# A change to a kernel

A Trainium2 kernel in raw Bass for eight cores. Each change is traced through the code before it is run; then its result is given, and at the end why.

## The inputs

From the reference program:

~~~python
D_MODEL = 1024
BATCH = 1
SEQ = 1024
DEPTH = 1
CHUNK = 64
RMS_EPS = 1e-6
LN_EPS = 1e-5
D_FF = 2816
DN_HEADS = 8
DN_DK = 128
DN_DV = 128
DN_CONV = 4
DN_QK = DN_HEADS * DN_DK
DN_V = DN_HEADS * DN_DV
GM_GROUPS = 8
GM_WIDTH = 1024
GM_CH = GM_WIDTH // GM_GROUPS
GM_CHUNK = 128
D_IN = 2 * DN_QK + 2 * DN_V + 2 * DN_HEADS + 2 * GM_WIDTH + 2 * D_MODEL
kernel_name = "hybrid_deltanet_gmlp_macaron"
_drawn_inputs = setup_inputs
def setup_inputs(seed: int = 0) -> dict:
    key = jax.random.key(seed)
    ks = iter(jax.random.split(key, 32))
    f32 = jnp.float32
    def dense(shape, fan_in):
        return jax.random.normal(next(ks), shape, f32) * (fan_in ** -0.5)
    def gain(shape):
        return 1.0 + 0.05 * jax.random.normal(next(ks), shape, f32)
    L = DEPTH
    x = jax.random.normal(next(ks), (BATCH, SEQ, D_MODEL), f32)
    ffn1_norm_w = gain((L, D_MODEL))
    ffn1_w_gate = dense((L, D_MODEL, D_FF), D_MODEL)
    ffn1_w_up = dense((L, D_MODEL, D_FF), D_MODEL)
    ffn1_w_down = dense((L, D_FF, D_MODEL), D_FF)
    mix_norm_w = gain((L, D_MODEL))
    w_in = dense((L, D_MODEL, D_IN), D_MODEL)
    dn_conv_w = dense((L, DN_CONV, 2 * DN_QK + DN_V), DN_CONV)
    dn_a_log = jnp.log(jax.random.uniform(next(ks), (L, DN_HEADS), f32, 1.0, 16.0))
    dt = jnp.exp(jax.random.uniform(next(ks), (L, DN_HEADS), f32, np.log(1e-3), np.log(1e-1)))
    dn_dt_bias = dt + jnp.log(-jnp.expm1(-dt))
    dn_out_norm_w = gain((L, DN_DV))
    dn_w_o = dense((L, DN_V, D_MODEL), DN_V)
    sgu_norm_w = gain((L, GM_WIDTH))
    sgu_norm_b = 0.02 * jax.random.normal(next(ks), (L, GM_WIDTH), f32)
    sgu_w_s = 0.5 * dense((L, GM_GROUPS, GM_CHUNK, GM_CHUNK), GM_CHUNK)
    sgu_b = gain((L, GM_GROUPS, GM_CHUNK))
    gmlp_w_o = dense((L, GM_WIDTH, D_MODEL), GM_WIDTH)
    w_out = dense((L, D_MODEL, D_MODEL), D_MODEL)
    ffn2_norm_w = gain((L, D_MODEL))
    ffn2_w_gate = dense((L, D_MODEL, D_FF), D_MODEL)
    ffn2_w_up = dense((L, D_MODEL, D_FF), D_MODEL)
    ffn2_w_down = dense((L, D_FF, D_MODEL), D_FF)
    final_norm_w = gain((D_MODEL,))
    return {"x": x, "ffn1_norm_w": ffn1_norm_w, "ffn1_w_gate": ffn1_w_gate, "ffn1_w_up": ffn1_w_up,
            "ffn1_w_down": ffn1_w_down, "mix_norm_w": mix_norm_w, "w_in": w_in, "dn_conv_w": dn_conv_w,
            "dn_a_log": dn_a_log, "dn_dt_bias": dn_dt_bias, "dn_out_norm_w": dn_out_norm_w,
            "dn_w_o": dn_w_o, "sgu_norm_w": sgu_norm_w, "sgu_norm_b": sgu_norm_b, "sgu_w_s": sgu_w_s,
            "sgu_b": sgu_b, "gmlp_w_o": gmlp_w_o, "w_out": w_out, "ffn2_norm_w": ffn2_norm_w,
            "ffn2_w_gate": ffn2_w_gate, "ffn2_w_up": ffn2_w_up, "ffn2_w_down": ffn2_w_down,
            "final_norm_w": final_norm_w}
def setup_inputs(seed=0):
    import zlib
    import numpy as np
    out = dict(_drawn_inputs(seed))
    spreads = {}
    factors = {'dn_out_norm_w': 3.534,
     'sgu_norm_w': 8.0,
     'sgu_norm_b': 32.94,
     'sgu_b': 3.664,
     'ffn2_norm_w': 3.222}
    for name, (base, spread) in spreads.items():
        noise = np.random.default_rng([zlib.crc32(name.encode()), seed]).standard_normal(out[name].shape)
        drawn = base * np.exp(spread * noise) if base else spread * noise
        out[name] = __import__('jax').numpy.asarray(drawn.astype(out[name].dtype))
    for name, factor in factors.items():
        out[name] = (out[name] * factor).astype(out[name].dtype)
    return out
~~~

## The kernel

This version passes the check below. Parts that the changes do not touch are left out, as marked.

~~~python
import concourse.bass as bass
import numpy as np
from concourse import mybir
from contextlib import ExitStack
P = 128
CORES = 8
SEQ = 1024
OWN = SEQ // CORES
HALVES = 2
HALF = SEQ // HALVES
D = 1024
DT = D // P
# ... lines 13 to 16 left out
TAPS = 4
C = 128
NCH = HALF // C
HG = 4
# ... lines 21 to 23 left out
BLK = 512
NB = D // BLK
KPS = 2
GU2 = FF // (BLK // 2)
OWN0 = HALF - OWN
GM_CHUNK_BLOCK = 64
LATE = 3
# ... lines 31 to 36 stand in the diff
STAGES = ("G", "tk", "kk", "KS") + tuple(f"{n}{l}" for l in range(1, 5) for n in ("xp", "up")) + (
    "x5", "u5", "x6", "u6", "TR", "Kv")
SLOW = {"kk": 2, "KS": 2, "TR": 2, "Kv": 2}
CHUNK_WEIGHTS = (1.3, 1, 1, 0.8)
class Unit:
    def __init__(self, kind, p, i, g, u, slots, kts):
        self.kind, self.p, self.i, self.g, self.u, self.slots, self.kts = kind, p, i, g, u, slots, kts
class Plan:
    def __init__(self):
        self.units, self.kts, self.at = [], [], {}
    def unit(self, kind, p=0, i=0, g=0, kts=()):
# ... lines 48 to 53 left out
def make_plan():
    plan = Plan()
# ... lines 56 to 67 left out
        for kind, after in (("abT", 1), ("cum", 2)) + ((("xs", 1), ("xd", 3)) if p == 0 else ()):
            names.insert(names.index(("v", after + 1)), (kind, 0))
        kv.append([plan.unit(k, p, h, 0, [DT] if k in ("k", "v", "ab") else []) for k, h in names])
    mid = []
    def blocks(out, kind, n, slots=DT // KPS):
# ... lines 73 to 90 left out
    for kind, n, s in (("ya", NB, DT // KPS), ("wo", NB, DT // KPS), ("gu2", GU2, DT // KPS), ("dn2", NB, FT // KPS)):
# ... lines 92 to 96 left out
def spread_over(pieces, chunks, stages, chunk_weights):
    places = [(c, s) for c in chunks for s in STAGES]
    weights = [w * stages.get(s[:2], 1) for w in chunk_weights for s in STAGES]
    out, done, took, reached = {}, 0, 0.0, 0.0
    scale = sum(map(cost, pieces)) / sum(weights)
# ... lines 102 to 109 left out
def build(nc, x, vec, cst, w_gate1, w_up1, w_down1, w_q, w_k, w_v, w_ba, w_mix, w_yb, w_ya, w_out, w_gu2, w_dn2,
# ... lines 111 to 113 left out
    AX = mybir.AxisListType
    plan, ffn, kv, mid, tail = make_plan()
    fill = spread_over([(u, 0) for u in ffn[1]], range(NCH), {}, [1] * NCH)
    fill.update(spread_over(mid[:-KEPT], range(NCH, 2 * NCH), SLOW, CHUNK_WEIGHTS))
    U, kept = plan.at, mid[-KEPT:]
    first_mid, first_tail = mid[0][0].slots[0], tail[0][0].slots[0]
    ctx = ExitStack()
    with ctx:
        KB = 1024
        here = [(nc.sbuf_base + 63) // 64 * 64]
# ... lines 124 to 127 left out
        def tile(name, shape, dt, at):
            return nc.alloc_sbuf_tensor_at(name, shape, dt, offset=at)
        def new(name, shape, dt=f32):
            return tile(name, shape, dt, region(int(np.prod(shape[1:])) * 4))
        XH_AT, XL_AT, HH_AT, HL_AT, H_AT, K_AT, V_AT = (region(16 * KB) for _ in range(7))
        half = [P, DT, HALF]
        xh, xl = tile("xh", half, f32r, XH_AT), tile("xl", half, f32r, XL_AT)
        hh, hl = tile("hh", half, f32r, HH_AT), tile("hl", half, f32r, HL_AT)
        h = tile("h", half, f32, H_AT)
        kf, vf = tile("kf", half, f32, K_AT), tile("vf", half, f32, V_AT)
        DN_AT = here[0]
        dn = {(n, g): new(f"dn_{n}{g}", [P, HG, w]) for n, w in (
            ("S", P), ("TT", P), ("Tf", 2 * B32), ("X", P), ("D", P), ("AT", P), ("Ktm", P), ("V", P), ("NT", P),
            ("TTc", B32), ("Tc", B32), ("Xc", B32), ("X6", 2 * B32)) for g in range(2)}
        DN_SIZE = here[0] - DN_AT
# ... lines 143 to 148 stand in the diff
        def tail_tile(name, dt):
            e_at[0] += 4 * KB
            assert e_at[0] <= DN_AT + DN_SIZE
            return tile(name, [P, DT * P], dt, e_at[0] - 4 * KB)
        raws += [tail_tile(f"w_raw{s}", f32) for s in range(RAW_RING, RAW_RING + 2)]
        raws += [tile(f"w_raw{RAW_RING + 2 + j}", [P, DT * P], f32, at) for j, at in enumerate(
# ... lines 155 to 174 stand in the diff
        vecs, ident, upper, ones = new("vecs", [P, V_ALL]), new("ident", [P, P]), new("upper", [P, P]), new("ones", [P, P])
        lnb, la, ngb, eg, kd, gl = (new(n, [P, NCH * HEADS]) for n in ("lnb", "la", "ngb", "eg", "kd", "gl"))
        dn_w = new("dn_w", [P, P])
        halo = new("halo", [P, 2 * HEADS, 4])
        col = [new(f"col{n}", [P, 8]) for n in range(6)]
        st, bnst, consts, a_rate = new("st", [P, 16]), new("bnst", [P, 16]), new("consts", [P, 8]), new("a_rate", [P, 8])
# ... lines 181 to 187 left out
        ab_z, ab_y, ab_t = (over(n, (k, 0), [P, HALF]) for n, k in (("ab_z", "X"), ("ab_y", "D"), ("ab_t", "AT")))
        conv_late = tile("conv_late", [P, HALF + 8], f32, GATE_AT)
        sq, conv_in = over("sq", ("AT", 1), [P, HALF]), over("conv_in", ("Ktm", 0), [P, HALF + 8])
        own = [P, D]
        qf = tile("qf", [P, HEADS, OWN], f32, HH_AT)
        gv, gu, go = (tile(n, own, f32, HH_AT + 4 * KB * (j + 1)) for j, n in enumerate(("gv", "gu", "go")))
# ... lines 194 to 200 stand in the diff
        on, h2 = (tile(n, own, f32, V_AT + 4 * KB * j) for j, n in ((2, "on"), (3, "h2")))
        h3, y_out = tile("h3", own, f32, HH_AT + 8 * KB), tile("y_out", own, f32, HL_AT)
        sq2 = tile("sq2", own, f32, HL_AT + 8 * KB)
        hh2, hl2 = tile("hh2", [P, FT, OWN], f32r, XH_AT), tile("hl2", [P, FT, OWN], f32r, XL_AT)
        sg2 = [tile(f"sg2_{n}", [P, BLK // 2], f32, XH_AT + 12 * KB + KB * n) for n in range(2)]
        hid = [tile(f"hid{n}", [P, BLK // 2], f32, XH_AT + 14 * KB + KB * n) for n in range(2)]
        NACC = 4
        acc = [ctx.enter_context(nc.psum_tensor(f"acc{s}", [P, HALF], f32)) for s in range(NACC)]
        aux = [ctx.enter_context(nc.psum_tensor(f"aux{s}", [P, HALF], f32)) for s in range(4)]
        bank = {(g, n): aux[2 * g + n][:, :].rearrange("p (h i) -> p h i", h=HG) for g in range(2) for n in range(2)}
        bankc = {(g, n): aux[2 * g + n][:, 0:HG * B32].rearrange("p (h i) -> p h i", h=HG) for g in range(2) for n in range(2)}
        bank64 = {(g, n): aux[2 * g + n][:, 0:HG * 2 * B32].rearrange("p (h i) -> p h i", h=HG)
                  for g in range(2) for n in range(2)}
        bankt = {g: aux[2 * g][:, HALF // 2:HALF // 2 + HG * B32].rearrange("p (h i) -> p h i", h=HG) for g in range(2)}
# ... lines 215 to 221 stand in the diff
        setup, delta_zero, pad, masks_r = sem("setup"), sem("delta_zero"), sem("pad"), sem("masks_r")
        carrier, out_sem = sem("carrier"), sem("out_sem")
        nm = {n: sem(f"norm_{n}") for n in ("hi", "ready", "sq", "zero", "added", "sums", "root", "inv", "diag", "bc", "rstd")}
        ff = {n: sem(f"ffn_{n}") for n in ("gate", "silu", "up", "prod", "hi", "ready", "down")}
        cv = {n: sem(f"conv_{n}") for n in ("in", "step", "done", "silu")}
        l2 = {n: sem(f"l2_{n}") for n in ("sq", "sum", "ln", "inv", "used")}
        ab = {n: sem(f"ab_{n}") for n in ("z", "act", "dve", "cols", "gv", "gact")}
        ds = {n: sem(f"dn_{n}") for n in (
# ... lines 230 to 241 stand in the diff
                if u.kind in ("k", "v"):
                    conv_index[u] = len(conv_index)
        for u, _s in mid:
            if u.kind in ("v", "q"):
                conv_index[u] = len(conv_index)
        PROJ = ("gv", "gu", "go", "ga", "gb")
# ... lines 248 to 253 left out
        def bank_read(u):
# ... lines 255 to 261 left out
            if u in conv_index:
                return cv["done"], conv_index[u] + 1
            if k in ("ab", "abT", "cum"):
                return {"ab": (ab["z"], u.p + 1), "abT": (ab["cols"], 2 * u.p + 2), "cum": (ab["gact"], 3 * u.p + 3)}[k]
            if k in ("xs", "xd"):
                return nm["root" if k == "xs" else "rstd"], 3
            if k in PROJ:
# ... lines 269 to 275 stand in the diff
            return 2 * c + g + 1
        def bc_mid(t, n):
            return t.unsqueeze(1).to_broadcast([P, n, t.shape[-1]])
# ... lines 279 to 286 left out
        def heads(g):
            return slice(HG * g, HG * g + HG)
        def own_chunk(c):
            return slice((c % NCH) * C, (c % NCH) * C + C)
        LAST = 2 * NCH - 1
        lane = slice(LANE_A, LANE_A + HEADS)
# ... lines 293 to 301 stand in the diff
                return acc_done, u.u + 1
            return w_used, sum(t < len(v.slots) - 1 for v, t in plan.kts[:n + 1])
        def evacuated(p, u):
            if u.kind == "k" and u.i < 2:
                return []
            return [U["k", p, 0, 0], U["k", p, 1, 0], u] if u.kind == "ab" else [u]
# ... lines 308 to 328 left out
        def slot_width(n):
            u, s = plan.kts[n]
            if u.kind == "ab":
                return DT * AB
            return u.kts[s] * (P if u.kts[s] != KPS else BLK)
        block = ctx.enter_context(nc.Block())
        @block.sync
        def _(sp):
            sp.dma_start(vecs[:, :], vec).then_inc(vec_in, 16)
            for k in range(DT):
                sp.dma_start(h[:, k, :], x[0, k]).then_inc(x_in[0][k], 16)
# ... lines 340 to 348 stand in the diff
                    elif b < RAW_RING + 4:
                        sp.wait_ge(pr["mix_read"], NB)
                    elif b == RAW_RING + 4:
# ... lines 352 to 358 stand in the diff
        @block.gpsimd
        def _(pool):
            nc.gpsimd.memset(ones[:, :], 1.0).then_inc(setup, 1)
            for n, v in enumerate((RMS_EPS, LN_EPS, L2_EPS, -0.5 * float(np.log(P)), 1.0)):
                nc.gpsimd.memset(consts[:, n:n + 1], v).then_inc(setup, 1)
# ... lines 364 to 373 left out
            for n in filter(by_pool, range(len(plan.kts))):
                u = plan.kts[n][0]
                if u is U["ab", 0, 0, 0]:
                    pool.wait_ge(nm["ready"], 2 * DT)
                    pool.wait_ge(nm["sq"], 2 * DT)
# ... lines 379 to 394 stand in the diff
                    nc.gpsimd.memset(total[:, :], 0.0).then_inc(nm["zero"], 1)
                    pool.wait_ge(nm["zero"], 3)
                if u.p == 0 and u.kind == "k" and u.i >= HEADS // 2:
                    for k in (2 * u.i - HEADS, 2 * u.i - HEADS + 1):
                        pool.wait_ge(x_in[1][k // (DT // 2)], 16)
                        pool.wait_ge(nm["added"], 2 * DT + k)
# ... lines 401 to 406 stand in the diff
            done = [0]
# ... lines 408 to 419 stand in the diff
                if k:
                    act.wait_ge(nm["added"], DT * i + k)
                A(sq[:, :], h[:, k, :], ACT.Square).then_inc(nm["sq"], 1)
            def root(i, source, ready=None):
                act.wait_ge(*(ready or (nm["sums"], (i + 1) // 2 + 1)))
                A(col[i][:, 0:NCH], source[:, 0:NCH], ACT.Sqrt, bias=consts[:, 0:1], scale=1.0 / D).then_inc(nm["root"], 1)
            def broadcast(i, source, ready=None):
                act.wait_ge(*(ready or (nm["bc"], (i + 1) // 2 + 1)))
                A(rstd[i % 2][:, :], source[:, :], ACT.Copy).then_inc(nm["rstd"], 1)
# ... lines 429 to 462 left out
            def kv_pieces(p):
                for u in kv[p]:
# ... lines 465 to 489 left out
                    for w in evacuated(p, u):
# ... lines 491 to 494 left out
                        A(t, t, ACT.Silu).then_inc(cv["silu"], 1)
                        if w.kind == "k" and w.i < HG:
                            l2_square(p * HEADS + w.i, kf[:, w.i, :], w)
                    if u.kind == "k" and u.i >= HG + 2:
                        l2_square(p * HEADS + u.i - 2, kf[:, u.i - 2, :], U["k", p, u.i - 2, 0])
                    if at == ("k", 3):
                        beta_decay(p)
                    if at == ("k", 5):
# ... lines 503 to 508 stand in the diff
                    if s == "G":
                        act.wait_ge(ds["G"], dv(c, g))
                        if c:
# ... lines 512 to 514 left out
                        last.then_inc(ds["D"], 1)
# ... lines 516 to 542 left out
            def mid_piece(u, s):
# ... lines 544 to 549 left out
                if u.kind in PROJ:
# ... lines 551 to 553 left out
                    A(dst[:, o], acc[u.u % NACC][:, :], f, scale=rc).then_inc(pr["act"], 1)
                elif u.kind == "v":
                    act.wait_ge(cv["done"], conv_index[u] + 1)
                    A(vf[:, u.i, :], vf[:, u.i, :], ACT.Silu).then_inc(cv["silu"], 1)
                elif u.kind == "q" and u.i % HG == HG - 1:
                    b = u.i // HG
                    t = qf[:, heads(b), :].rearrange("p h i -> p (h i)")
# ... lines 561 to 567 stand in the diff
                        act.wait_ge(acc_done, U["qs", 0, b, 0].u + 1)
                        A(t[:, :], t[:, :], ACT.Ln, bias=consts[:, 2:3]).then_inc(l2["ln"], 1)
                    for b in range(NB):
                        t = acc[U["qs", 0, b, 0].u % NACC]
                        act.wait_ge(l2["ln"], L2_Q + b + 1)
                        A(t[:, :], t[:, :], ACT.Exp, scale=-0.5, bias=consts[:, 3:4]).then_inc(l2["inv"], 1)
                elif u.kind == "hT":
                    act.wait_ge(acc_done, u.u + 1)
# ... lines 576 to 585 stand in the diff
            for k in range(DT):
                act.wait_ge(x_in[0][k], 16)
                A(xh[:, k, :], h[:, k, :], ACT.Copy, scale=vecs[:, V_N1 + k:V_N1 + k + 1]).then_inc(nm["hi"], 1)
# ... lines 589 to 613 left out
            for g in range(2):
                act.wait_ge(tl["o_var"], g + 1)
                A(st[:, 4 + HG * g:4 + HG * g + HG], st[:, 4 + HG * g:4 + HG * g + HG], ACT.Sqrt, bias=consts[:, 0:1],
                  scale=1.0 / P).then_inc(tl["o_root"], 1)
# ... lines 618 to 625 left out
            def tail_piece(u, s):
# ... lines 627 to 629 left out
                if (u, s) in m_flips:
                    g = m_flips[u, s]
                    act.wait_ge(tl["mT"], g + 1)
                    A(mh[:, heads(g), :], bank[g, 1], ACT.Copy).then_inc(tl["mh"], 1)
                if (u, s) in h2_flips:
                    g = h2_flips[u, s]
                    act.wait_ge(tl["h2T"], g + 1)
                    for k in range(HG * g, HG * g + HG):
                        A(x2h[:, k, :], bank[g, 0][:, k % HG, :], ACT.Copy,
# ... lines 639 to 664 stand in the diff
                act.dma_start(out[:, o], y_out[:, o]).then_inc(out_sem, 16)
        @block.vector
        def _(dve):
            TT, TS, STT = nc.vector.tensor_tensor, nc.vector.tensor_scalar, nc.vector.scalar_tensor_tensor
            mult, add, sub = ALU.mult, ALU.add, ALU.subtract
            done = [0]
            def splits(through):
# ... lines 672 to 681 stand in the diff
            def low(i, k, vcol):
                dve.wait_ge(nm["hi"], DT * i + k + 1)
                STT(xl[:, k, :], h[:, k, :], vecs[:, vcol + k:vcol + k + 1], xh[:, k, :].bitcast(f32), mult, sub)\
                    .then_inc(nm["ready"], 1)
            def zero_total(i):
                nc.vector.memset(total[:, :], 0.0).then_inc(nm["zero"], 1)
# ... lines 688 to 706 left out
            def ffn_piece(u):
# ... lines 708 to 734 left out
                ahead(u.slots[0])
            steps = [0]
            def step(ins):
                ins.then_inc(cv["step"], 1)
                steps[0] += 1
# ... lines 740 to 746 stand in the diff
                dve.wait_ge(acc_done, u.u + 1)
                if conv_index[u]:
# ... lines 749 to 755 stand in the diff
                        TT(src[:, 0:TAPS - 1], kept, ones[:, 0:TAPS - 1], mult).then_inc(pad, 1)
                    else:
                        TT(kept, a[:, n - TAPS + 1:n], rstd[1][:, n - TAPS + 1:n], mult).then_inc(pad, 1)
                    TT(src[:, TAPS - 1:TAPS - 1 + n], a[:, :], rstd[1][:, :], mult).then_inc(cv["in"], 1)
                    if u.p:
                        dve.wait_ge(pad, 2 + 2 * HEADS + row - HEADS + 1)
                dve.wait_ge(cv["in"], conv_index[u] + 1)
                tap = V_CW + row * TAPS
                part = a[:, 0:n]
# ... lines 765 to 895 left out
            def mid_piece(u, s):
# ... lines 897 to 904 left out
                a_h = a[:, :].rearrange("p (h i) -> p h i", h=HG)
                if u.kind == "qs" and u.i == NB - 1:
                    for b in range(NB):
                        t = qf[:, heads(b), :].rearrange("p h i -> p (h i)")
                        dve.wait_ge(l2["inv"], L2_Q + b + 1)
                        TT(t, t, acc[U["qs", 0, b, 0].u % NACC][:, :], mult).then_inc(l2["used"], 1)
# ... lines 911 to 926 stand in the diff
                    TT(z[:, :], z[:, :], sb[:, :], add).then_inc(pr["zs"], 1)
                    nc.vector.memset(w_st[:, :].rearrange("p (m t) -> p m t", m=HEADS)[GM_CHUNK_BLOCK:P, :, 0:GM_CHUNK_BLOCK],
                                     0.0).then_inc(pr["w_st"], 1)
                if u.kind == "go":
                    dve.wait_ge(pr["act"], PROJ.index("go") * NB + u.i + 1)
                    t = go[:, o].rearrange("p (h i) -> p h i", h=HG)
                    TT(t, t, bc_mid(dn_w[:, :], HG), mult).then_inc(pr["gd"], 1)
                if u.kind == "mix":
                    dve.wait_ge(acc_done, u.u + 1)
                    t = z[:, o].rearrange("p (h i) -> p h i", h=HG)
                    TT(t, a_h, bc_row(vecs[:, V_SBIAS + HG * u.i:V_SBIAS + HG * u.i + HG], P), add).then_inc(pr["mix_read"], 1)
# ... lines 938 to 946 stand in the diff
                    TT(gb[:, o], a[:, :], gb[:, o], mult).then_inc(pr["yb"], 1)
            zero_total(0)
            dve.wait_ge(vec_in, 16)
# ... lines 950 to 983 left out
            for g in range(2):
                inv = st[:, 4 + HG * g:4 + HG * g + HG]
                dve.wait_ge(tl["o_root"], g + 1)
                nc.vector.reciprocal(inv, inv).then_inc(tl["o_inv"], 1)
            for g in range(2):
                inv = st[:, 4 + HG * g:4 + HG * g + HG]
# ... lines 990 to 1006 left out
            def tail_piece(u, s):
# ... lines 1008 to 1022 left out
                if (u, s) in h2_flips:
                    g = h2_flips[u, s]
                    dve.wait_ge(tl["x2h"], HG * g + HG)
                    for k in range(HG * g, HG * g + HG):
                        STT(x2l[:, k, :], bank[g, 0][:, k % HG, :], vecs[:, V_N2 + k:V_N2 + k + 1],
                            x2h[:, k, :].bitcast(f32), mult, sub).then_inc(tl["x2l"], 1)
                if u.kind == "wo" and last:
                    dve.wait_ge(acc_done, u.u + 1)
# ... lines 1031 to 1042 stand in the diff
                    dve.wait_ge(acc_done, u.u + 1)
                    dve.wait_ge(tl["silu"], u.i + 1)
                    if u.i >= 2:
                        dve.wait_ge(tl["hidT"], u.i - 1)
                    STT(hid[u.i % 2][:, :], a[:, BLK // 2:BLK], st[:, 13:14], sg2[u.i % 2][:, :], mult, mult)\
                        .then_inc(tl["hid"], 1)
                if u.kind == "dn2" and last:
                    dve.wait_ge(acc_done, u.u + 1)
# ... lines 1051 to 1061 stand in the diff
                STT(y_out[:, o], h3[:, o], st[:, 14:15], fw[:, o], mult, mult).then_inc(tl["out"], 1)
        @block.tensor
        def _(pe):
            MM = nc.tensor.matmul
            def bank_free(u):
                if u.u >= NACC:
# ... lines 1068 to 1076 stand in the diff
                bank_free(u)
                kt = u.kts[0]
                for k in range(kt):
                    if ready is not None:
                        pe.wait_ge(ready[0], ready[1] + k + 1)
                    MM(o, hi[:, k, :], a[:, k, part], start=(k == 0), stop=False)
                    MM(o, hi[:, k, :], z_[:, k, part], start=False, stop=False)
                    last = MM(o, lo[:, k, :], a[:, k, part], start=False, stop=(k == kt - 1))
# ... lines 1085 to 1091 stand in the diff
                if s == 0:
                    bank_free(u)
                for j in range(KPS):
                    k = s * KPS + j
                    if ready is not None:
                        for rs, rv in ready(k):
                            pe.wait_ge(rs, rv)
                    first, end = k == 0, s == len(u.slots) - 1 and j == KPS - 1
# ... lines 1100 to 1105 stand in the diff
            def sums(i, t, unit_done=None):
                pe.wait_ge(nm["added"], DT * i + DT)
                for c in range(NCH):
                    last = MM(t[:, c:c + 1], total[:, c * P:c * P + P], ones[:, 0:1], start=True, stop=True)
                last.then_inc(nm["sums"] if unit_done is None else unit_done, 1)
# ... lines 1111 to 1283 left out
            own_at = slice(OWN0, HALF)
            def mid_piece(u, s):
                a4 = acc[u.u % NACC][:, :].rearrange("p (h i) -> p h i", h=HG)
# ... lines 1287 to 1302 stand in the diff
                        pe.wait_ge(pr["zs"], 1)
                        pe.wait_ge(pr["w_st"], 1)
                    if u.kind == "sgT":
                        pe.wait_ge(pr["sg"], u.i + 1)
# ... lines 1307 to 1331 left out
            def tail_piece(u, s):
                if (u, s) in hidden_after:
                    hidden_flip(hidden_after[u, s])
                first = u.i == 0
                if u.kind == "ya":
                    positions(u, s, lambda k: oh[:, k, :], lambda k: ol[:, k, :],
                              ready=(lambda k: [(tl["ol"], k // HG + 1)]) if first else None)
                elif u.kind == "wo":
                    positions(u, s, lambda k: mh[:, k, :], lambda k: ml[:, k, :],
                              ready=(lambda k: [(tl["ml"], k // HG + 1)]) if first else None)
                elif u.kind == "gu2":
                    positions(u, s, lambda k: x2h[:, k, :], lambda k: x2l[:, k, :],
                              ready=(lambda k: [(tl["x2l"], k + 1)]) if first else None)
                else:
                    positions(u, s, lambda k: hh2[:, k, :], lambda k: hl2[:, k, :],
                              ready=(lambda k: [(tl["hl"], k // 2 + 1)]) if first else None)
# ... lines 1348 to 1442 left out
~~~

## The check

Each version is built for the chip and then run in the instruction-level simulator with its race detector on. The run must end, and the outputs must be finite and agree with the reference within bounds. A version can fail by a data race, a semaphore race, a deadlock, NaN or inf, wrong values, a read of memory that it has not written, or a refusal by the build. The simulator fills memory that was never written with NaN and refuses most reads of bytes that still belong to an earlier tile. The race detector takes semaphore waits and drains, with what follows from them, as order. Queue order serves between TensorE's matmuls and transposes, except in the row-tile case below; on another engine it does not order a compute instruction's write after an earlier compute instruction's read, whatever the distance. It also counts as data races, when nothing orders them, two engines on one PSUM bank and 32-partition quadrant, reads included; two matmuls from different row tiles of one tiling mode into one bank and quadrant; and two Pool instructions in which different Q7 cores both read or both write the same 16 partitions, the cores being counted from each operand's start partition. A wait on an engine's compute instruction covers its earlier compute instructions. Most reads of SBUF or PSUM bytes last written under another tensor's name are refused, padding included.

## Change 1, to the kernel above

~~~diff
--- before.py
+++ after.py
@@ -31,6 +31,8 @@
 KEPT = NB * KPS
 RMS_EPS, LN_EPS, L2_EPS = 1e-6, 1e-5, 1e-6
 RAW_RING, SPLIT_RING = 3, 3
+RAW_MID = (0, 1, 2, 11, 12, 13, 14, 15, 16)
+PLAIN = ("q", "gv", "gu", "go", "ga", "gb", "yb")
 RAW_TAIL, SPLIT_RING_E = (5, 6, 7, 3, 4, 0, 1, 2, 8, 9, 10), 4
 V_N1, V_NM, V_N2, V_DT, V_AL, V_SBIAS, V_CW = 0, 8, 16, 24, 25, 26, 34
 V_ALL = V_CW + 3 * HEADS * TAPS
@@ -143,6 +145,7 @@
         bound, blocks = new("bound", [P, P]), new("blocks", [P, 6, B32])
         bound_r, ident_r = new("bound_r", [P, P], f32r), new("ident_r", [P, P], f32r)
         raws = [new(f"w_raw{s}", [P, DT * P]) for s in range(RAW_RING)]
+        SPLIT_AT = here[0]
         his = [new(f"w_hi{s}", [P, DT * P], f32r) for s in range(SPLIT_RING)]
         los = [new(f"w_lo{s}", [P, DT * P], f32r) for s in range(SPLIT_RING)]
         e_at = [DN_AT + 4 * KB]
@@ -155,20 +158,33 @@
             (H_AT + 4 * KB, H_AT + 8 * KB, HH_AT, H_AT + 12 * KB, HH_AT + 4 * KB, HH_AT + 12 * KB))]
         his += [tail_tile(f"w_hi{s}", f32r) for s in range(SPLIT_RING, SPLIT_RING_E)]
         los += [tail_tile(f"w_lo{s}", f32r) for s in range(SPLIT_RING, SPLIT_RING_E)]
+        raws += [tile(f"w_raw{len(raws) + j}", [P, DT * P], f32, SPLIT_AT + 4 * KB * j) for j in range(2 * SPLIT_RING)]
+        split_home = {0: (11, 14), 1: (12, 15), 2: (13, 16), 3: (17, 17)}
+        def plain(n):
+            return plan.kts[n][0].kind in PLAIN
+        first_plain = min(n for n in range(len(plan.kts)) if plain(n))
         def raw_buffer(n):
-            return n % RAW_RING if n < first_tail else RAW_TAIL[(n - first_tail) % len(RAW_TAIL)]
+            if n < first_plain:
+                return n % RAW_RING
+            return RAW_MID[(n - first_plain) % len(RAW_MID)] if n < first_tail else RAW_TAIL[(n - first_tail) % len(RAW_TAIL)]
         def split_buffer(n):
             return n % SPLIT_RING if n < first_tail else (n - first_tail + SPLIT_RING) % SPLIT_RING_E
-        def ring(n, buffer):
-            before = [m for m in range(max(0, n - 2 * len(RAW_TAIL)), n) if buffer(m) == buffer(n)]
-            return buffer(n), before[-1] if before else None
-        raw_of, split_of, raw_fills, seen = [], [], [], {}
+        raw_of, split_of, raw_fills, raw_after, split_after = [], [], [], [], []
+        seen, user = {}, {}
         for n in range(len(plan.kts)):
-            raw_of.append(ring(n, raw_buffer))
-            split_of.append(ring(n, split_buffer))
-            b = raw_of[n][0]
+            b = raw_buffer(n)
+            raw_of.append(b)
             seen[b] = seen.get(b, 0) + 1
             raw_fills.append(seen[b])
+            raw_after.append(user.get(b))
+            user[b] = n, "raw"
+            split_of.append(None if plain(n) else split_buffer(n))
+            split_after.append([])
+            if not plain(n):
+                for home in split_home[split_of[n]]:
+                    if home in user and user[home] not in split_after[n]:
+                        split_after[n].append(user[home])
+                    user[home] = n, "split"
         GATE_AT = here[0]
         gate_s, up_s, total = (new(n, [P, HALF]) for n in ("gate_s", "up_s", "total"))
         rstd = [new(f"rstd{n}", [P, HALF]) for n in range(2)]
@@ -194,7 +210,10 @@
         ga, gb, z, ht = (tile(n, own, f32, HL_AT + 4 * KB * j) for j, n in enumerate(("ga", "gb", "z", "ht")))
         sw, sb, w_st = (tile(n, own, f32, H_AT + 4 * KB * j) for j, n in enumerate(("sw", "sb", "w_st")))
         feat = [P, DT, OWN]
-        sgh, sgl = tile("sgh", feat, f32r, H_AT + 12 * KB), tile("sgl", feat, f32r, HH_AT + 4 * KB)
+        sgf = tile("sgf", feat, f32, H_AT + 12 * KB)
+        XN = OWN + TAPS - 1
+        xn = tile("xn", [P, DT, XN + 1], f32, GATE_AT + 4 * HALF + 64)
+        q_sq = [tile(f"q_sq{b}", [P, BLK], f32, HL_AT + 8 * KB + 4 * BLK * b) for b in range(NB)]
         fw = tile("fw", own, f32, H_AT)
         oh, ol, mh, ml = (tile(n, feat, f32r, K_AT + 4 * KB * j) for j, n in enumerate(("oh", "ol", "mh", "ml")))
         x2h, x2l = (tile(n, feat, f32r, V_AT + 4 * KB * j) for j, n in enumerate(("x2h", "x2l")))
@@ -215,7 +234,7 @@
         quad = [slice(B32 * b, B32 * b + B32) for b in range(P // B32)]
         def sem(name):
             return ctx.enter_context(nc.semaphore(name))
-        w_loaded = [sem(f"w_loaded{s}") for s in range(len(RAW_TAIL))]
+        w_loaded = [sem(f"w_loaded{s}") for s in range(len(raws))]
         w_hi_done, w_ready, w_ready_pool, w_used, acc_done = sem("w_hi_done"), sem("w_ready"), sem("w_ready_pool"), sem("w_used"), sem("acc_done")
         x_in = [[sem(f"x_in{p}_{k}") for k in range((DT, 2)[p])] for p in range(HALVES)]
         vec_in, cst_in, rows_in, fw_in = sem("vec_in"), sem("cst_in"), sem("rows_in"), sem("fw_in")
@@ -230,12 +249,12 @@
             "G", "D", "tk", "Kd", "kk", "NT", "L0", "TT", "T", "qk", "AT", "qS", "qd", "tv", "V",
             "KS", "eKS", "Rr", "xp", "X", "up", "x5", "X5", "u5", "T5", "x6", "X6", "u6", "T6", "TR", "vn", "o", "Kv",
             "S")}
-        pr = {n: sem(f"proj_{n}") for n in ("act", "hT", "bn", "var", "root", "inv", "z", "zw", "zs", "w_st", "gd",
-                                            "mix_read", "sg", "sgh", "sgl", "yb")}
+        rows_sq, rows_stat, rows_root = sem("rows_sq"), sem("rows_stat"), sem("rows_root")
+        pr = {n: sem(f"proj_{n}") for n in ("act", "hT", "ln", "root", "zw", "zs", "w_st", "gd",
+                                            "mix_read", "sg", "sgf", "xn", "yb")}
         tl = {n: sem(f"tail_{n}") for n in (
-            "o_sq", "o_var", "o_root", "o_inv", "o_n", "on", "oT", "oh", "ol", "ya", "m", "mT", "mh", "ml", "h2", "n2_sq",
-            "n2_var", "n2_root", "n2_inv", "h2T", "x2h", "x2l", "silu", "hid", "hidT", "hh", "hl", "h3", "nf_sq",
-            "nf_sum", "nf_root", "nf_inv", "out")}
+            "o_sq", "o_var", "o_root", "o_inv", "o_n", "on", "oT", "oh", "ol", "ya", "m", "mT", "mh", "ml", "h2",
+            "h2T", "x2h", "x2l", "silu", "hid", "hidT", "hh", "hl", "h3", "out")}
         conv_index = {}
         for units in kv:
             for u in units:
@@ -269,7 +288,7 @@
                 return pr["act"], PROJ.index(k) * NB + u.i + 1
             if k == "qs":
                 return l2["used"], L2_Q + u.i + 1
-            return {"hT": pr["hT"], "mix": pr["mix_read"], "sgT": pr["sgl"], "yb": pr["yb"], "ya": tl["ya"],
+            return {"hT": pr["hT"], "mix": pr["mix_read"], "sgT": pr["sgf"], "yb": pr["yb"], "ya": tl["ya"],
                     "wo": tl["h2"], "gu2": tl["hid"], "dn2": tl["h3"]}[k], u.i + 1
         L2_Q = 2 * HEADS
         def dv(c, g):
@@ -293,9 +312,14 @@
         def l2_batch(p, b):
             return [(p * HEADS + hd, hd) for hd in range(HG * b, HG * b + HG)]
         def by_pool(n):
-            return plan.kts[n][0].kind in ("k", "ab", "v", "q", "yb") + PROJ
+            return plan.kts[n][0].kind in ("k", "ab", "v")
         def lo_done(n):
-            return w_ready_pool if by_pool(n) else w_ready, sum(by_pool(m) == by_pool(n) for m in range(n + 1))
+            return w_ready_pool if by_pool(n) else w_ready, sum(by_pool(m) == by_pool(n) for m in range(n + 1) if not plain(m))
+        def hi_done(n):
+            return w_hi_done, sum(not plain(m) for m in range(n + 1))
+        def released(use):
+            n, role = use
+            return slot_used(n) if role == "split" or plain(n) else lo_done(n)
         def slot_used(n):
             u, s = plan.kts[n]
             if s == len(u.slots) - 1:
@@ -340,9 +364,9 @@
                 if k < 2:
                     sp.dma_start(raws[k][:, :], slot_source(k)).then_inc(w_loaded[k], 16)
             for n in range(2, len(plan.kts)):
-                b, before = raw_of[n]
+                b, before = raw_of[n], raw_after[n]
                 if before is not None:
-                    sp.wait_ge(*lo_done(before))
+                    sp.wait_ge(*released(before))
                 if n >= first_tail and b >= RAW_RING and before is None:
                     if b < RAW_RING + 2:
                         sp.wait_ge(ds["o"], 2)
@@ -352,7 +376,7 @@
                         sp.wait_ge(ds["qS"], 2)
                     elif b < RAW_RING + 7:
                         sp.wait_ge(pr["yb"], NB)
-                    else:
+                    elif b == RAW_RING + 7:
                         sp.wait_ge(tl["on"], 2)
                 sp.dma_start(raws[b][:, 0:slot_width(n)], slot_source(n)).then_inc(w_loaded[b], 16)
             sp.wait_ge(out_sem, 16 * NB)
@@ -379,16 +403,8 @@
                     for b in range(2):
                         ks = slice(b * DT // 2, (b + 1) * DT // 2)
                         pool.dma_start(h[:, ks, :], x[1, ks].rearrange("k p t -> p k t")).then_inc(x_in[1][b], 16)
-                if n == U["q", 1, HG, 0].slots[0]:
-                    pool.wait_ge(pr["hT"], NB)
-                    pool.dma_start(w_st[:, :], w_s.rearrange("p m t -> p (m t)")).then_inc(rows_in, 16)
-                    pool.dma_start(sw[:, :], rows[0]).then_inc(rows_in, 16)
-                    pool.dma_start(sb[:, :], rows[1]).then_inc(rows_in, 16)
-                if n == U["ga", 0, 0, 0].slots[0]:
-                    pool.wait_ge(pr["zw"], 1)
-                    pool.dma_start(fw[:, :], rows[2]).then_inc(fw_in, 16)
-                w, b, r = slot_width(n), split_of[n][0], raw_of[n][0]
-                pool.wait_ge(w_hi_done, n + 1)
+                w, b, r = slot_width(n), split_of[n], raw_of[n]
+                pool.wait_ge(*hi_done(n))
                 tt(los[b][:, 0:w], raws[r][:, 0:w], his[b][:, 0:w].bitcast(f32), ALU.subtract).then_inc(w_ready_pool, 1)
                 if u is U["k", 0, 3, 0]:
                     pool.wait_ge(nm["rstd"], 2)
@@ -401,6 +417,13 @@
                         tt(sq[:, :], h[:, k, :], h[:, k, :], ALU.mult).then_inc(nm["sq"], 1)
                         pool.wait_ge(nm["sq"], 2 * DT + k + 1)
                         tt(total[:, :], total[:, :], sq[:, :], ALU.add).then_inc(nm["added"], 1)
+            pool.wait_ge(pr["hT"], NB)
+            pool.wait_ge(pr["xn"], DT)
+            pool.dma_start(w_st[:, :], w_s.rearrange("p m t -> p (m t)")).then_inc(rows_in, 16)
+            pool.dma_start(sw[:, :], rows[0]).then_inc(rows_in, 16)
+            pool.dma_start(sb[:, :], rows[1]).then_inc(rows_in, 16)
+            pool.wait_ge(pr["zw"], 1)
+            pool.dma_start(fw[:, :], rows[2]).then_inc(fw_in, 16)
         @block.scalar
         def _(act):
             A = nc.scalar.activation
@@ -408,12 +431,14 @@
             def splits(through):
                 while done[0] <= min(through, len(plan.kts) - 1):
                     n = done[0]
-                    w, (b, before), r = slot_width(n), split_of[n], raw_of[n][0]
+                    done[0] += 1
+                    if plain(n):
+                        continue
+                    w, b, r = slot_width(n), split_of[n], raw_of[n]
                     act.wait_ge(w_loaded[r], 16 * raw_fills[n])
-                    if before is not None:
-                        act.wait_ge(*slot_used(before))
+                    for use in split_after[n]:
+                        act.wait_ge(*released(use))
                     A(his[b][:, 0:w], raws[r][:, 0:w], ACT.Copy).then_inc(w_hi_done, 1)
-                    done[0] += 1
             def ahead(n):
                 splits(n + split_lead(n))
             def square(i, k):
@@ -503,6 +528,10 @@
                         l2_inverse(l2_batch(p, 0))
                     if at == ("v", 4 - 2 * p):
                         l2_inverse(l2_batch(p, 1))
+                        if p:
+                            for k in range(DT):
+                                A(xn[:, k, 0:XN], h[:, k, HALF - XN:HALF], ACT.Copy, scale=vecs[:, V_NM + k:V_NM + k + 1])\
+                                    .then_inc(pr["xn"], 1)
             def stage(c, s):
                 for g in range(2):
                     B = lambda n: dn[n, g][:, :, :]
@@ -561,7 +590,7 @@
                     act.wait_ge(cv["done"], conv_index[u] + 1)
                     A(t, t, ACT.Silu).then_inc(cv["silu"], 1)
                     act.wait_ge(cv["silu"], Q_SILU + b + 1)
-                    A((up_s, total)[b][:, :], t, ACT.Square).then_inc(l2["sq"], 1)
+                    A(q_sq[b][:, :], t, ACT.Square).then_inc(l2["sq"], 1)
                 elif u.kind == "qs" and u.i == NB - 1:
                     for b in range(NB):
                         t = acc[U["qs", 0, b, 0].u % NACC]
@@ -576,10 +605,10 @@
                     A(ht[:, o], acc[u.u % NACC][:, :], ACT.Copy).then_inc(pr["hT"], 1)
                 elif u.kind == "sgT":
                     act.wait_ge(acc_done, u.u + 1)
-                    A(sgh[:, heads(u.i), :], acc[u.u % NACC][:, :].rearrange("p (h i) -> p h i", h=HG), ACT.Copy)\
-                        .then_inc(pr["sgh"], 1)
+                    A(sgf[:, heads(u.i), :], acc[u.u % NACC][:, :].rearrange("p (h i) -> p h i", h=HG), ACT.Copy)\
+                        .then_inc(pr["sgf"], 1)
                 if u.kind == "gu" and u.i == 0:
-                    act.wait_ge(pr["var"], 1)
+                    act.wait_ge(pr["ln"], NB + 1)
                     A(st[:, 2:3], st[:, 1:2], ACT.Sqrt, bias=consts[:, 1:2]).then_inc(pr["root"], 1)
             act.wait_ge(setup, 6)
             act.wait_ge(vec_in, 16)
@@ -639,26 +668,26 @@
                           scale=vecs[:, V_N2 + k:V_N2 + k + 1]).then_inc(tl["x2h"], 1)
                 if u.kind == "wo" and last:
                     act.wait_ge(tl["h2"], u.i + 1)
-                    A(sq2[:, o], h2[:, o], ACT.Square).then_inc(tl["n2_sq"], 1)
+                    A(sq2[:, o], h2[:, o], ACT.Square).then_inc(rows_sq, 1)
                 if u.kind == "gu2" and u.i == 0 and s == 1:
-                    act.wait_ge(tl["n2_var"], 1)
-                    A(st[:, 13:14], st[:, 12:13], ACT.Sqrt, bias=consts[:, 0:1], scale=1.0 / D).then_inc(tl["n2_root"], 1)
+                    act.wait_ge(rows_stat, 1)
+                    A(st[:, 13:14], st[:, 12:13], ACT.Sqrt, bias=consts[:, 0:1], scale=1.0 / D).then_inc(rows_root, 1)
                 if (u, s) in hidden_after:
                     hidden_hi(hidden_after[u, s])
                 if u.kind == "gu2" and last:
                     if u.i == 0:
-                        act.wait_ge(tl["n2_inv"], 1)
+                        act.wait_ge(rows_stat, 2)
                     act.wait_ge(acc_done, u.u + 1)
                     if u.i >= 2:
                         act.wait_ge(tl["hid"], u.i - 1)
                     A(sg2[u.i % 2][:, :], acc[u.u % NACC][:, 0:BLK // 2], ACT.Silu, scale=st[:, 13:14]).then_inc(tl["silu"], 1)
                 if u.kind == "dn2" and last:
                     act.wait_ge(tl["h3"], u.i + 1)
-                    A(sq2[:, o], h3[:, o], ACT.Square).then_inc(tl["nf_sq"], 1)
+                    A(sq2[:, o], h3[:, o], ACT.Square).then_inc(rows_sq, 1)
             for u, s in tail:
                 tail_piece(u, s)
-            act.wait_ge(tl["nf_sum"], 1)
-            A(st[:, 14:15], st[:, 14:15], ACT.Sqrt, bias=consts[:, 0:1], scale=1.0 / D).then_inc(tl["nf_root"], 1)
+            act.wait_ge(rows_stat, 3)
+            A(st[:, 14:15], st[:, 14:15], ACT.Sqrt, bias=consts[:, 0:1], scale=1.0 / D).then_inc(rows_root, 1)
             for b in range(NB):
                 o = slice(BLK * b, BLK * b + BLK)
                 act.wait_ge(tl["out"], b + 1)
@@ -672,10 +701,10 @@
                 while done[0] <= min(through, len(plan.kts) - 1):
                     n = done[0]
                     done[0] += 1
-                    if by_pool(n):
+                    if plain(n) or by_pool(n):
                         continue
-                    w, b, r = slot_width(n), split_of[n][0], raw_of[n][0]
-                    dve.wait_ge(w_hi_done, n + 1)
+                    w, b, r = slot_width(n), split_of[n], raw_of[n]
+                    dve.wait_ge(*hi_done(n))
                     TT(los[b][:, 0:w], raws[r][:, 0:w], his[b][:, 0:w].bitcast(f32), sub).then_inc(w_ready, 1)
             def ahead(n):
                 splits(n + split_lead(n))
@@ -740,7 +769,7 @@
                 dve.wait_ge(cv["step"], steps[0])
             def conv(u):
                 row = {"q": 0, "k": HEADS, "v": 2 * HEADS}[u.kind] + u.i
-                a, first = acc[u.u % NACC], OWN0 - TAPS + 1 if u.kind == "q" else 0
+                a = acc[u.u % NACC]
                 n = HALF - (OWN0 if u.kind == "q" else 0)
                 dst = {"k": kf, "v": vf, "q": qf}[u.kind][:, u.i, :]
                 kept = None if u.kind == "q" else halo[:, row - HEADS, 0:TAPS - 1]
@@ -749,7 +778,7 @@
                     dve.wait_ge(cv["done"], conv_index[u])
                 src = conv_late if u in late else conv_in
                 if u.kind == "q":
-                    TT(src[:, 0:n + TAPS - 1], a[:, first:], rstd[1][:, first:], mult).then_inc(cv["in"], 1)
+                    TT(src[:, 0:XN], a[:, 0:XN], rstd[1][:, HALF - XN:], mult).then_inc(cv["in"], 1)
                 else:
                     if u.p:
                         dve.wait_ge(pad, 2 + row - HEADS + 1)
@@ -911,16 +940,15 @@
                 if u.kind == "gu" and u.i == 0:
                     for b in range(NB):
                         dve.wait_ge(pr["act"], b + 1)
-                        nc.vector.bn_stats(bnst[:, 6 * b:6 * b + 6], gv[:, BLK * b:BLK * b + BLK]).then_inc(pr["bn"], 1)
-                    dve.wait_ge(pr["bn"], NB)
-                    nc.vector.bn_aggr(st[:, 0:2], bnst[:, 0:12]).then_inc(pr["var"], 1)
+                        nc.vector.bn_stats(bnst[:, 6 * b:6 * b + 6], gv[:, BLK * b:BLK * b + BLK]).then_inc(pr["ln"], 1)
+                    dve.wait_ge(pr["ln"], NB)
+                    nc.vector.bn_aggr(st[:, 0:2], bnst[:, 0:12]).then_inc(pr["ln"], 1)
                 if u.kind == "gu" and u.i == 1:
                     dve.wait_ge(pr["root"], 1)
-                    nc.vector.reciprocal(st[:, 3:4], st[:, 2:3]).then_inc(pr["inv"], 1)
-                    dve.wait_ge(pr["inv"], 1)
-                    dve.wait_ge(pr["var"], 1)
-                    TS(z[:, :], gv[:, :], st[:, 0:1], st[:, 3:4], sub, mult).then_inc(pr["z"], 1)
-                    dve.wait_ge(pr["z"], 1)
+                    nc.vector.reciprocal(st[:, 3:4], st[:, 2:3]).then_inc(pr["ln"], 1)
+                    dve.wait_ge(pr["ln"], NB + 2)
+                    TS(z[:, :], gv[:, :], st[:, 0:1], st[:, 3:4], sub, mult).then_inc(pr["ln"], 1)
+                    dve.wait_ge(pr["ln"], NB + 3)
                     dve.wait_ge(rows_in, 48)
                     TT(z[:, :], z[:, :], sw[:, :], mult).then_inc(pr["zw"], 1)
                     dve.wait_ge(pr["zw"], 1)
@@ -938,9 +966,6 @@
                     dve.wait_ge(pr["mix_read"], u.i + 1)
                     dve.wait_ge(pr["act"], PROJ.index("gu") * NB + u.i + 1)
                     TT(z[:, o], z[:, o], gu[:, o], mult).then_inc(pr["sg"], 1)
-                if u.kind == "sgT":
-                    dve.wait_ge(pr["sgh"], u.i + 1)
-                    TT(sgl[:, heads(u.i), :], a_h, sgh[:, heads(u.i), :].bitcast(f32), sub).then_inc(pr["sgl"], 1)
                 if u.kind == "yb":
                     dve.wait_ge(acc_done, u.u + 1)
                     dve.wait_ge(pr["act"], PROJ.index("gb") * NB + u.i + 1)
@@ -1031,12 +1056,12 @@
                     dve.wait_ge(pr["hT"], u.i + 1)
                     TT(h2[:, o], a[:, :], ht[:, o], add).then_inc(tl["h2"], 1)
                 if u.kind == "gu2" and u.i == 0 and s == 0:
-                    dve.wait_ge(tl["n2_sq"], NB)
-                    nc.vector.tensor_reduce(st[:, 12:13], sq2[:, :], AX.X, add).then_inc(tl["n2_var"], 1)
+                    dve.wait_ge(rows_sq, NB)
+                    nc.vector.tensor_reduce(st[:, 12:13], sq2[:, :], AX.X, add).then_inc(rows_stat, 1)
                 if u.kind == "gu2" and u.i == 0 and s == 2:
-                    dve.wait_ge(tl["n2_root"], 1)
-                    nc.vector.reciprocal(st[:, 13:14], st[:, 13:14]).then_inc(tl["n2_inv"], 1)
-                    dve.wait_ge(tl["n2_inv"], 1)
+                    dve.wait_ge(rows_root, 1)
+                    nc.vector.reciprocal(st[:, 13:14], st[:, 13:14]).then_inc(rows_stat, 1)
+                    dve.wait_ge(rows_stat, 2)
                 if (u, s) in hidden_after:
                     hidden_lo(hidden_after[u, s])
                 if u.kind == "gu2" and last:
@@ -1051,11 +1076,11 @@
                     STT(h3[:, o], a[:, :], 0.5, h2[:, o], mult, add).then_inc(tl["h3"], 1)
             for u, s in tail:
                 tail_piece(u, s)
-            dve.wait_ge(tl["nf_sq"], NB)
-            nc.vector.tensor_reduce(st[:, 14:15], sq2[:, :], AX.X, add).then_inc(tl["nf_sum"], 1)
-            dve.wait_ge(tl["nf_root"], 1)
-            nc.vector.reciprocal(st[:, 14:15], st[:, 14:15]).then_inc(tl["nf_inv"], 1)
-            dve.wait_ge(tl["nf_inv"], 1)
+            dve.wait_ge(rows_sq, 2 * NB)
+            nc.vector.tensor_reduce(st[:, 14:15], sq2[:, :], AX.X, add).then_inc(rows_stat, 1)
+            dve.wait_ge(rows_root, 2)
+            nc.vector.reciprocal(st[:, 14:15], st[:, 14:15]).then_inc(rows_stat, 1)
+            dve.wait_ge(rows_stat, 4)
             dve.wait_ge(fw_in, 16)
             for b in range(NB):
                 o = slice(BLK * b, BLK * b + BLK)
@@ -1068,9 +1093,9 @@
                     pe.wait_ge(*bank_read(plan.units[u.u - NACC]))
             def features(u, a, z_, ready=None):
                 n = u.slots[0]
-                b = split_of[n][0]
+                b = split_of[n]
                 m = AB if u.kind == "ab" else P
-                part = slice(HALF // 2 if u.kind == "q" else 0, HALF)
+                part = slice(0, HALF)
                 hi, lo = (t[b][:, 0:slot_width(n)].rearrange("p (k m) -> p k m", m=m) for t in (his, los))
                 o = acc[u.u % NACC][0:m, part]
                 pe.wait_ge(*lo_done(n))
@@ -1085,7 +1110,7 @@
                 last.then_inc(acc_done, 1)
             def positions(u, s, a, z_, ready=None):
                 n = u.slots[s]
-                b = split_of[n][0]
+                b = split_of[n]
                 hi, lo = (t[b][:, :].rearrange("p (k m) -> p k m", k=KPS) for t in (his, los))
                 o = acc[u.u % NACC][:, :]
                 pe.wait_ge(*lo_done(n))
@@ -1100,6 +1125,29 @@
                     MM(o, a(k), hi[:, j, :], start=first, stop=False)
                     MM(o, a(k), lo[:, j, :], start=False, stop=False)
                     last = MM(o, z_(k), hi[:, j, :], start=False, stop=end)
+                last.then_inc(acc_done if s == len(u.slots) - 1 else w_used, 1)
+            def query(u):
+                n = u.slots[0]
+                w = raws[raw_of[n]][:, :].rearrange("p (k m) -> p k m", m=P)
+                pe.wait_ge(w_loaded[raw_of[n]], 16 * raw_fills[n])
+                bank_free(u)
+                for k in range(DT):
+                    if u.i == 0:
+                        pe.wait_ge(pr["xn"], k + 1)
+                    last = MM(acc[u.u % NACC][:, 0:XN], w[:, k, :], xn[:, k, 0:XN], start=(k == 0), stop=(k == DT - 1))
+                last.then_inc(acc_done, 1)
+            def plain_positions(u, s, a, ready=None):
+                n = u.slots[s]
+                w = raws[raw_of[n]][:, :].rearrange("p (k m) -> p k m", k=KPS)
+                pe.wait_ge(w_loaded[raw_of[n]], 16 * raw_fills[n])
+                if s == 0:
+                    bank_free(u)
+                for j in range(KPS):
+                    k = s * KPS + j
+                    if ready is not None:
+                        pe.wait_ge(*ready(k))
+                    end = s == len(u.slots) - 1 and j == KPS - 1
+                    last = MM(acc[u.u % NACC][:, :], a(k), w[:, j, :], start=k == 0, stop=end)
                 last.then_inc(acc_done if s == len(u.slots) - 1 else w_used, 1)
             def carry():
                 pe.sem_inc(carrier, 1)
@@ -1287,16 +1335,16 @@
                 if u.kind == "v":
                     features(u, xh, xl)
                 elif u.kind in PROJ:
-                    positions(u, s, lambda k: xh[:, k, own_at], lambda k: xl[:, k, own_at])
+                    plain_positions(u, s, lambda k: xn[:, k, TAPS - 1:XN])
                 elif u.kind == "q":
-                    features(u, xh, xl)
+                    query(u)
                 elif u.kind == "qs":
                     bank_free(u)
                     pe.wait_ge(l2["sq"], L2_Q + u.i + 1)
-                    MM(acc[u.u % NACC][:, :], ones[:, :], (up_s, total)[u.i][:, :], start=True, stop=True).then_inc(acc_done, 1)
+                    MM(acc[u.u % NACC][:, :], ones[:, :], q_sq[u.i][:, :], start=True, stop=True).then_inc(acc_done, 1)
                 elif u.kind == "yb":
-                    positions(u, s, lambda k: sgh[:, k, :], lambda k: sgl[:, k, :],
-                              ready=(lambda k: [(pr["sgl"], k // HG + 1)]) if u.i == 0 else None)
+                    plain_positions(u, s, lambda k: sgf[:, k, :],
+                                    ready=(lambda k: (pr["sgf"], k // HG + 1)) if u.i == 0 else None)
                 else:
                     bank_free(u)
                     if u.kind == "mix":
~~~

### Trace

1. Hunks in order.
   - Constants: `RAW_MID` (nine buffers) and `PLAIN` kinds.
   - Layout: `SPLIT_AT`; raws 11 to 16 laid over `his`/`los` 0 to 2; `raw_after`/`split_after` replace `ring`.
   - Tiles: `sgf` replaces `sgh`/`sgl`; `xn` over `up_s`/`total`; `q_sq` in HL.
   - Semaphores: `w_loaded` is 17 long; `rows_sq`, `rows_stat`, `rows_root`, `pr["ln"]` and `pr["sgf"]` merge or replace others, and `pr["xn"]` is new.
   - Helpers: `bank_read` for sgT; `by_pool`, `lo_done`, `hi_done`, `released`.
   - SP: waits go through `released`.
   - Pool: row DMAs move behind its loop.
   - ACT: splits skip plain slots; `xn` is written; squares go to `q_sq`; `sgf` is copied.
   - DVE: plain slots skipped; q conv reads columns 0 to 130; statistics counts change.
   - PE: `query` and `plain_positions` feed fp32 raws directly.

2. Buffer numbers. `raws` holds 3, then 2, then the six listed offsets, so 11. The comprehension evaluates at `len(raws)` 11 and makes 11 to 16. With 4 KiB tiles, j=0..2 coincide with `his` 0..2 and j=3..5 with `los` 0..2. `split_home` gives 0:(11,14), 1:(12,15), 2:(13,16), which matches. Home 17 is no raw buffer, and split buffer 3 lies in the DN area as before.

3. First plain slots. Plain index 0..2 takes raws 0..2, waiting `lo_done` of the last split users of the raws. Index 3 takes raw 11, whose user is `(n,"split")`, so SP waits `slot_used(n)`: PE has finished both `his[0]` and `los[0]`. Index 6 takes raw 14 on the same wait. Index 9 returns to raw 0 and waits `slot_used` of index 0. Each wait names an earlier slot, so SP in order closes no cycle.

4. Could a non-plain slot follow `first_plain` in mid? A late v whose raw is 11 and split is 0 would list itself in `split_after` and wait on its own `lo_done`. The mid order is in left-out lines. Late v feeds the DeltaNet value stages of the second half, which start at chunk 4 where mid begins, while q is wanted only for own positions; `conv_index` also names v and q in mid. That supports v before q but does not print it.

5. Into the tail, taking v first: q has 8 slots, PROJ 5*2*4 = 40, yb 8, so 56. Index 48 uses 48%9=3, raw 11; 49 raw 12; 50 raw 13; 51 raw 14; 52 raw 15; 53 raw 16; 54 raw 0; 55 raw 1. Tail slot 56 uses split 3, with no home. Slot 57 uses split 0 and waits slots 48 and 51; slot 58 waits 49 and 52; slot 59 waits 50 and 53. The awaited slots are nine and six earlier. Even ACT running four slots ahead waits only for a slot behind its current one, and yb needs no ACT work beyond `sgf` issued before it. No deadlock arises. `los` writes follow through `hi_done`.

6. Tail raws. Buffers 5 to 10 keep first-use waits on `mix_read`, `qS`, `yb` and `on`. Raw 8 at H_AT+12 KiB is `sgf`, read by PE before `pr["yb"]` reaches NB. Raw 9 is `gv`'s place, free since z. Raw 0 waits for slot 54 through `slot_used`. The new `elif b == RAW_RING + 7` still names 10.

7. Split counts. ACT increments `w_hi_done` once per non-plain n, and `hi_done` counts exactly those. Pool handles k, ab, v; DVE skips those and plain; `lo_done` filters `not plain(m)` for both. `w_used` is incremented in `plain_positions` on s=0..2 and `acc_done` on s=3, as `slot_used` counts. `query` has one slot and increments `acc_done`.

8. `w_loaded` is now waited on by PE for plain fills and by ACT for others. Could fill f+1 meet the wait for f? SP issues f+1 only after `released` of f, which needs that wait to have passed. The semaphore total falls: +6 loaded, -3 in pr, -8 in tl, +3 rows.

9. `xn` bytes: start GATE_AT+2112, length 8*132*4 = 4224, end GATE_AT+6336. `conv_late` ends at 520*4 = 2080, clear by 32 bytes. It covers most of `up_s`, all of `total` and 192 bytes of `rstd[0]`. `rstd[0]` holds norm 2, used in the half-1 FFN; conv reads `rstd[1]`. `total`'s last reduction is norm 3, whose PE sums precede ACT's own `broadcast`, and the write comes after `l2_inverse` of the last key batch. The body of `l2_square` is left out; the placement behind the inverse is consistent with its square buffers being consumed.

10. `xn` values: `h*V_NM` over h[381:512]. The q conv multiplies by `rstd[1][:, 381:]`, 131 wide, equal to the old `OWN0 - TAPS + 1`. PROJ uses columns 3..130, positions 384..511, and keeps `scale=rc`. The operand written is all that is read; pad column 131 is untouched by readers.

11. Do readers of `xn` wait? `query` waits `pr["xn"]` 1..8 for q 0. PROJ has no wait, relying on PE order behind q; this needs q before gv, whose order is not printed. The old Pool hook loading sw/sb at q HG, ahead of their use in gu, agrees with it.

12. Write-after-read on h: Pool's DMAs into H wait `hT` NB and `xn` DT. ACT's `sgf` over h[6:8] follows its own `xn` read through pr xn, PE's query, then `acc_done`; queue order alone is not used. Pool waits `zw` before loading fw over `sw`; Pool has no later loop work anyone could need.

13. `q_sq` takes HL+8..12 KiB, the bytes of z. FFN reads of `hl` are long finished. DVE writes z at gu 1. If qs precedes gu, DVE has waited `l2["inv"]`, set behind `l2["ln"]`, behind qs `acc_done`, so PE's read is ordered. This again rests on q and qs preceding gu.

14. Operand legality: `query` has lhsT [128,128] and rhs 131 columns, fp32; `plain_positions` has lhsT [128,128], rhs 512 fp32, one 2 KiB bank. The Trainium skill's TensorE page puts the moving limit at 512 for all dtypes. Both operands are fp32, and `start` is set only at k=0.

15. The q conv reads acc[:,0:131] then writes part = a[:,0:128]; the read increments `cv["in"]` and the next step waits for it. This closes.

16. Statistics: `pr["ln"]` counts bn_stats 1,2, bn_aggr 3, reciprocal 4, z 5; waits are 2, 3 (ACT), 4, 5. `rows_sq` goes 2 then 4, `rows_stat` 1,2,3,4, `rows_root` 1,2; each has one incrementing engine. ACT rewrites `sq2` for h3 only after `rows_stat` 2, past the first reduce.

17. sgT: ACT alone reads the bank and increments `sgf` to i+1, matching `bank_read`. yb block 0 waits 1 for k<4 and 2 for k>=4; block 1 follows on PE.

18. No printed line gives a failure. The riskiest new access is `xn` laid over `up_s`, `total` and `rstd[0]`; it closes by its place behind `l2_inverse(l2_batch(p, 1))` and by `pe.wait_ge(pr["xn"], k + 1)`. The unseen mid order is the remaining risk. The forecast is a pass.

Verdict before the run: it passes the check (chance of passing: 77 in 100).

### Result

The version deadlocked.

~~~text
DeadlockException: Deadlock detected!
simulate(): machine quiescent with 10 timeline(s) still parked — deadlock:
  Core 0: ACT waits for PE, PE waits for DVE, DVE waits for ACT.
  Core 0: ACT is stuck at I-2481 (Activation, kernel.py:441): w_used (Sem120) is 36 and must be >= 37. PE I-13891 (Matmult, kernel.py:1127) would add 1, but comes 6 instructions after I-13884, where PE is stuck; 64 more instructions would add to it.
  Core 0: PE is stuck at I-13884 (EventSemaphore, just before kernel.py:1125): w_ready (Sem118) is 136 and must be >= 137. DVE I-5296 (TensorTensor, kernel.py:708) would add 1, but DVE is stuck at it; 81 more instructions would add to it.
  Core 0: DVE is stuck at I-5296 (TensorTensor, kernel.py:708): w_hi_done (Sem117) is 170 and must be >= 171. ACT I-2481 (Activation, kernel.py:441) would add 1, but ACT is stuck at it; 81 more instructions would add to it.
  Core 0: PL is stuck at I-14597 (EventSemaphore, just after kernel.py:426): barrier_Pool_Activation_PE_DVE_SP_gather (Sem96) is 0 and must be >= 4. ACT I-14588 (Drain, just after kernel.py:694) would add 1, but comes 218 instructions after I-2481, where ACT is stuck; 3 more instru
~~~

## Trying a fix

ACT is stuck on w_used >= 37, PE on w_ready >= 137, DVE on w_hi_done >= 171; the Pool line is cut. Before the tail, w_used gains 30 from PROJ and 6 from yb, so count 37 is PE's release of the first tail slot. Counts 137 and 171 leave 81 more each, and the tail has 82 slots, so they name that same slot. It uses split buffer 3. In `3: (17, 17)` the first pass sets `user[17] = n, "split"`; the second finds that new entry and appends it to `split_after[n]`. ACT therefore waits for PE to finish the slot whose high part ACT has yet to write. Every later use of buffer 3 repeats this. The repair can list home 17 once, which still keeps the wait for its previous user. The other entries have distinct homes.

~~~diff
--- before.py
+++ after.py
@@ -160,5 +160,5 @@
         los += [tail_tile(f"w_lo{s}", f32r) for s in range(SPLIT_RING, SPLIT_RING_E)]
         raws += [tile(f"w_raw{len(raws) + j}", [P, DT * P], f32, SPLIT_AT + 4 * KB * j) for j in range(2 * SPLIT_RING)]
-        split_home = {0: (11, 14), 1: (12, 15), 2: (13, 16), 3: (17, 17)}
+        split_home = {0: (11, 14), 1: (12, 15), 2: (13, 16), 3: (17,)}
         def plain(n):
             return plan.kts[n][0].kind in PLAIN
~~~

The first tail slot then has an empty `split_after`, and each later user of buffer 3 waits only for the slot four earlier. The next three tail slots wait for yb slots that PE has already finished when it reaches the tail. No tile, count or semaphore changes. What remains is what the deadlock hid: the merged `rows_sq`, `rows_stat` and `rows_root` counts, which close on recount, races reported late, and the final values. A pass is likely. Chance of passing: 87 in 100.

The patched version passed the check.

The run confirms that the deadlock is gone and that no race or wrong value stood behind it in the simulator; the patched version was not run on a chip. The patch cures the fault: only the wait of a slot on itself goes, while each later use of split buffer 3 still waits for the user before it. It adds no order and gives up no part of the change, and no other entry of `split_home` repeats a home.

## Why change 1 failed

The rule is that a wait cannot be met by an instruction that depends on the waiter. It follows from the code alone: `lo_done` of a slot needs its high part, and `slot_used` needs PE to have taken both.

Before the change, `ring` kept the search apart from the record: it looked through `range(max(0, n - 2 * len(RAW_TAIL)), n)`, so a slot could never be its own predecessor. The new loop reads and writes `user` in one pass over the homes, which is sound only while the homes of an entry are distinct.

A chip would hang too, since the hang page of the Trainium skill lists unsatisfiable semaphore waits as a cause; not run there.

The trace in hindsight. Step 5 went wrong at "Tail slot 56 uses split 3, with no home". The slot has home 17, listed twice. Step 2 had passed over it with "Home 17 is no raw buffer", which is true, but a home matters even where no raw buffer shares it. Running `for home in split_home[split_of[n]]` by hand for `(17, 17)` would have shown the second pass reading back what the first had stored.

That also falsifies step 5's claims that ACT "waits only for a slot behind its current one" and that "No deadlock arises". The slot arithmetic, 56 plain slots and the first tail slot in buffer 3, was right and led straight to the failing slot. Step 18's "No printed line gives a failure" is false, and the doubt it placed on the unseen mid order was not where the failure lay.

To carry over. When a build-time loop both looks up the last user of a buffer and records the current one, run it for every table entry, repeated keys included, and check that no slot is listed as its own predecessor.
